# Encoder step: sparse attention, convolution, gated mixing and routed expert network

A Trainium2 kernel in Tile, and a series of changes to it. Each change is traced through the code, then its result is given.

The kernel projects 512 prompt and 64 sample tokens, picks attention keys with `select`, runs attention and a gated convolution, mixes them, and sends each token through routed experts before a closing layer norm. Matmuls run on the Tensor engine, many with operands split into high and low parts, into PSUM tiles of the tags `acc`, `trp`, `dot` and `fifth`. Weights and tokens stream through pools of tagged tiles: `big` has seven large slots, and the experts use six `ring` tiles of four pieces, in which expert j+4 replaces expert j. Tile places the semaphores and the slot waits, `issue_after` and, in some changes, manual dependencies add order, and a manual block schedules PE, DVE and Activation for the expert units. Expert outputs are accumulated in `z_d` in DRAM, and the last loop normalises its rows into `o["y"]`.

## The inputs

The reference program's inputs, by name, type and shape:

~~~text
x_prompt: float32 [1, 512, 1024]
x_sample: float32 [1, 64, 1024]
cache_k: float32 [1, 1, 128, 2, 128]
cache_v: float32 [1, 1, 128, 2, 128]
cache_idx_k: float32 [1, 1, 128, 64]
state_conv: float32 [1, 1, 30, 1024]
c_prompt: float32 [1, 1024]
c_sample: float32 [1, 1024]
w_ada: float32 [1, 1024, 6144]
b_ada: float32 [1, 6144]
w_in: float32 [1, 1024, 6216]
w_att_out: float32 [1, 1024, 1024]
w_dw: float32 [1, 31, 1024]
b_dw: float32 [1, 1024]
conv_ln_g: float32 [1, 1024]
conv_ln_b: float32 [1, 1024]
w_conv_out: float32 [1, 1024, 1024]
w_o: float32 [1, 1024, 1024]
ln1_g: float32 [1, 1024]
ln1_b: float32 [1, 1024]
w_group: float32 [1, 1024, 4]
b_group: float32 [1, 4]
w_router: float32 [1, 1024, 16]
b_router: float32 [1, 16]
w_gate_up: float32 [1, 16, 1024, 512]
w_down: float32 [1, 16, 256, 1024]
ln2_g: float32 [1, 1024]
ln2_b: float32 [1, 1024]
~~~

## The kernel

This version passes the check below. Parts that the changes do not touch are left out, as marked.

~~~python
import math
from contextlib import ExitStack, nullcontext
import numpy as np
import concourse.bass as bass
import concourse.tile as tile
from concourse import mybir
from concourse._compat import with_exitstack
F32 = mybir.dt.float32
F32R = mybir.dt.float32r
BF = mybir.dt.bfloat16
I32 = mybir.dt.int32
AF = mybir.ActivationFunctionType
OP = mybir.AluOpType
AX = mybir.AxisListType
D = 1024
KT = 8
SEQ = 512
DEC = 64
PAST = 128
T = SEQ + DEC
NT = 5
TS = [128, 128, 128, 128, 64]
NH = 8
HD = 128
NIN = 6216
C_Q, C_K, C_QI, C_KI, C_GLU, C_GL = 0, 1024, 1536, 2048, 2120, 4168
CW = 31
EXT = SEQ + 30 + DEC
NE = 16
DE = 256
ALPHA = 2.0 ** 0.25
EPS = 1e-5
NEG = -1e30
MARK = -3e38
KP, KS = 128, 48
OOB = 1 << 20
NFIX = 4
NVAR = NE - NFIX
NPAIR = 2
NSMALL = 6
NFULL = NVAR - NSMALL
NHALF = NSMALL // 2
NOV = 9
def dap(a, offset, ap):
    return bass.AP(tensor=a.tensor, offset=a.offset + offset, ap=ap)
def bc(a, n):
    return a[:, :, None].to_broadcast([a.shape[0], a.shape[1], n])
@with_exitstack
def encoder_step(ctx: ExitStack, tc: tile.TileContext, a, o):
    nc = tc.nc
    V, S, G, PE, SY = nc.vector, nc.scalar, nc.gpsimd, nc.tensor, nc.sync
    def scratch(name, shape, dt=F32):
        return nc.dram_tensor(name, shape, dt).ap()
# ... lines 54 to 58 left out
    cst = ctx.enter_context(tc.tile_pool(name="cst", bufs=1))
    wp = ctx.enter_context(tc.tile_pool(name="wp", bufs=3))
    big = ctx.enter_context(tc.tile_pool(name="big", bufs=7))
    psum = ctx.enter_context(tc.tile_pool(name="psum", bufs=5, space=bass.MemoryType.PSUM))
    def slot(shape, dt=F32, name="slot"):
        return big.tile(shape, dt, name=name, tag="slot", padded_shape=None)
    def acc(name="acc"):
        return psum.tile([128, 512], F32, name=name, tag="acc", bufs=3)
    def trp(name="trp"):
        return psum.tile([128, 512], F32, name=name, tag="trp", bufs=2)
    def dot(name="dot"):
        return psum.tile([128, 512], F32, name=name, tag="dot", bufs=2)
    def fifth(name="fifth"):
        return psum.tile([128, 512], F32, name=name, tag="fifth", bufs=1)
    misc_ctx = ExitStack()
    misc = misc_ctx.enter_context(tc.tile_pool(name="misc", bufs=2))
    jp = wp.tile([128, 128], I32, name="jp", tag="wraw", bufs=2)
    G.iota(jp, pattern=[[1, 128]], base=0, channel_multiplier=-1)
    ident = cst.tile([128, 128], F32, name="ident")
    V.tensor_scalar(ident, jp, 0.0, None, op0=OP.is_equal)
    tri = cst.tile([128, 128], BF, name="tri")
    V.tensor_scalar(tri, jp, 0.0, None, op0=OP.is_gt)
    onesb = cst.tile([128, 128], BF, name="onesb")
    V.memset(onesb, 1.0)
    onesm = misc.tile([128, 128], F32, name="onesm", bufs=1)
    V.memset(onesm, 1.0 / D)
    iota4 = cst.tile([128, 4], F32, name="iota4")
    G.iota(iota4, pattern=[[1, 4]], base=0, channel_multiplier=0, allow_small_or_imprecise_dtypes=True)
    epst = cst.tile([128, 1], F32, name="epst")
    V.memset(epst, EPS)
    bias0 = misc.tile([128, 128], F32, name="bias0", bufs=1)
    V.memset(bias0, 0.0)
    V.memset(bias0[0:64, 64:128], NEG)
    rq = misc.tile([128, NT, 64], F32, name="rq", bufs=1)
    ri = misc.tile([128, NT, 32], F32, name="ri", bufs=1)
    pay = cst.tile([128, NT, 2, 2], I32, name="pay")
    for j in range(2):
        G.iota(pay[:, :, j, 0], pattern=[[128, NT]], base=0, channel_multiplier=1)
    modT = misc.tile([128, 2, 16], F32, name="modT", bufs=1)
    vecT = misc.tile([128, 56], F32, name="vecT", bufs=1)
    dwT = misc.tile([128, KT, CW], F32, name="dwT", bufs=1)
    cT = misc.tile([128, KT, 32], F32, name="cT", bufs=1)
    kT = misc.tile([128, 2, 704], F32, name="kT", bufs=1)
    stT = misc.tile([128, KT, 30], F32, name="stT", bufs=1)
    wis = misc.tile([128, NT, 8], F32, name="wis", bufs=1)
    def wload(src, dst_shape, eng=None):
        raw = wp.tile(dst_shape, F32, name="wraw", tag="wraw", bufs=2)
        raw_load[0] = (eng or SY).dma_start(raw, src).ins
        return raw
    raw_load, split_copy = [None], [None]
    def split(raw, shape, tag="w", bufs=3):
        return split_into([wp.tile(shape, F32R, name=tag + p, tag=tag + p, bufs=bufs) for p in ("hi", "lo")], raw)
    def split_into(parts, raw):
        hi, lo = parts
        split_copy[0] = S.copy(hi, raw).ins
        V.tensor_tensor(lo, raw, hi, op=OP.subtract)
        return hi, lo
    def mm3(out, lh, ll, rh, rl, start, stop):
        PE.matmul(out, lh, rl, start=start, stop=False)
        PE.matmul(out, lh, rh, start=False, stop=False)
        PE.matmul(out, ll, rh, start=False, stop=stop)
    def sample_parts(xs, xh, xl):
        S.copy(xs[:, :, 0:DEC], xh[:, :, SEQ:T])
        S.copy(xs[:, :, DEC:128], xl[:, :, SEQ:T])
    def sample_product(p, k0, kstep, xs, wh, wl):
        for k in range(k0, k0 + kstep):
            if k == 0:
                PE.matmul(p, xs[:, k, :], wh[:, k - k0, :], start=True, stop=False)
            PE.matmul(p[0:DEC], xs[:, k, 0:DEC], wl[:, k - k0, :], start=False, stop=False)
            if k > 0:
                PE.matmul(p, xs[:, k, :], wh[:, k - k0, :], start=False, stop=k == KT - 1)
    def tokens_product(ps, k0, kstep, xh, xl, xs, wh, wl):
        def one(k, t):
            sl = slice(128 * t, 128 * t + 128)
# ... lines 133 to 137 left out
    vrow = misc.tile([56, 128], F32, name="vrow", tag="S", bufs=2)
# ... lines 139 to 171 left out
    def ada_part(c):
# ... lines 173 to 178 left out
        row = misc.tile([128, 128], F32, name="row1", tag="S", bufs=2)
        return row, V.tensor_copy(row, p[:, 0:128]).ins
    def mod_part(c, row):
# ... lines 182 to 193 left out
        return last
    def fm_step(ps, w, h, k, xh, xl, m=128):
        sl = slice(288 * h, 288 * h + 288)
        wh, wl = w
# ... lines 198 to 200 left out
    dwrs = [misc.tile([CW, 512], F32, name="dwr", tag="rl", bufs=2) for _ in range(2)]
    stcs = [misc.tile([30, 512], F32, name="stc", tag="lg", bufs=3) for _ in range(2)]
# ... lines 203 to 220 left out
    for b in range(2):
        xs = misc.tile([DEC, 512], F32, name="xs", tag="t576", bufs=2)
# ... lines 223 to 258 left out
        def product(self):
            k = self.done
            self.done += 1
            if k == 0:
                self.p = fifth(self.name)
            for j in range(4):
                PE.matmul(self.p[32 * j:32 * j + 32, :], cT[:, k, :], self.ws[k // 2][:, k % 2, 512 * j:512 * j + 512],
                          start=k == 0, stop=k == KT - 1, tile_position=(0, 32 * j))
# ... lines 267 to 274 left out
    def fm(src, ncols, c0, xh, xl, m=128):
        with tc.high_priority(offset=400):
            raw = wcols(src, ncols, c0, m)
            ada_next("load")
            with tc.issue_after(hlast):
                w = split(raw, [128, KT, m])
        ps = [acc(), acc()]
        ada_next("product")
        for h in range(2):
            for k in range(KT):
                fm_step(ps, w, h, k, xh, xl, m)
        return ps
# ... lines 287 to 289 left out
    def small_loads():
        G.dma_start(rq, a["rope_q"])
        G.dma_start(ri, a["rope_i"])
        oobt = misc.tile([128, 243], I32, name="oobt", tag="t576", bufs=2)
# ... lines 294 to 307 left out
    tails = misc.tile([128, KT, 2, 30], F32, name="tails", tag="lg", bufs=3)
# ... lines 309 to 320 left out
    def gate_sigmoid(pb):
        sg = misc.tile([128, T], F32, name="sg", tag="t576", bufs=2)
# ... lines 323 to 347 left out
    for j in range(4):
        c = (j % 2) * 512
        SRC = ((0, tA), (2, tB)) if j < 2 else ((1, tA), (3, tB))
# ... lines 351 to 357 left out
    for s in range(2):
        for b in range(2):
# ... lines 360 to 362 left out
            ncv = misc.tile([128, 512], F32, name="ncv", tag="S", bufs=2)
# ... lines 364 to 373 left out
    ckt = misc.tile([128, 384], F32, name="ckt", tag="S", bufs=2)
# ... lines 375 to 396 left out
    def rope(xv, rot, tb):
        half = rot // 2
        n, nh = xv.shape[0], xv.shape[1]
        t1 = misc.tile([128, nh, rot], F32, name="rp1", tag="rp1", bufs=1)
        t2 = misc.tile([128, nh, rot], F32, name="rp2", tag="rp2", bufs=1)
# ... lines 402 to 405 left out
    def rope_heads(x, n, nh, rot, tab):
        rope(x.rearrange("p (h d) -> p h d", h=nh), rot,
             lambda c0, w: tab[0:n, None, c0:c0 + w].to_broadcast([n, nh, w]))
    def turn(dst, src, t):
        if t < 4:
            PE.transpose(dst, src, ident)
        else:
            PE.matmul(dst, src, ident2, start=True, stop=True)
    def key_col(t):
        return 128 * t if t < 4 else SEQ + PAST
    ps = fm(a["w_in"], NIN, C_KI, hh, hl, 72)
    kif = misc.tile([128, T], F32, name="kif", tag="t576", bufs=2)
# ... lines 418 to 422 left out
    kip = misc.tile([128, 4, 128], F32, name="kip", tag="t576", bufs=2)
    kis = misc.tile([128, 1, 128], F32, name="kis", tag="S", bufs=2)
    for kv, t0, t1, n in ((kip, 0, 4, 128), (kis, 4, 5, DEC)):
# ... lines 426 to 432 left out
        for t in range(t0, t1):
            PE.transpose(pk[:, 128 * (t - t0):128 * (t - t0) + n], kv[0:n, t - t0, :], ident[0:n, 0:n])
        S.copy(kiT[:, key_col(t0):key_col(t0) + (t1 - t0 - 1) * 128 + n], pk[:, 0:(t1 - t0 - 1) * 128 + n])
    ps = tm(C_QI, 512, 2)
    for t in range(NT):
        n = TS[t]
        st = misc.tile([128, 512], F32, name="st", tag=("S", "rl")[t % 2], bufs=2)
        S.copy(st, ps[t])
        rope_heads(st, 128, 8, 16, ri[:, t, :])
        pk = trp("pqi")
        for i in range(4):
            turn(pk[:, 128 * i:128 * i + n], st[:, 128 * i:128 * i + 128], t)
        S.copy(qiT[:, :, 128 * t:128 * t + n], pk.rearrange("p (h t) -> p h t", h=4)[:, :, 0:n])
    def select(t):
        n, L, k0 = TS[t], (128 * (t + 1), 192)[t == 4], (0, SEQ)[t == 4]
        rounds = (KP, KS)[t == 4] // 8
        sc = misc.tile([128, L], F32, name=f"sc{t}", tag=f"sc{t}", bufs=1)
        for h in range(8):
            pr = slice(64 * (h % 2), 64 * (h % 2) + 64)
            pdt = dot("pdot")
            PE.matmul(pdt[0:n, 0:L], qiT[pr, h // 2, 128 * t:128 * t + n], kiT[pr, k0:k0 + L], start=True, stop=True)
            rl = misc.tile([128, 512], F32, name="rl", tag="rl", bufs=2)
            S.activation(rl[0:n, 0:L], pdt[0:n, 0:L], AF.Relu, scale=0.125)
            if h == 0:
                V.tensor_scalar(sc[0:n, 0:L], rl[0:n, 0:L], wis[0:n, t, 0:1], 0.0, op0=OP.mult, op1=OP.add)
            else:
                V.scalar_tensor_tensor(sc[0:n, 0:L], rl[0:n, 0:L], wis[0:n, t, h:h + 1], sc[0:n, 0:L],
                                       op0=OP.mult, op1=OP.add)
        if t < 4:
            V.memset(sc[0:64, L - 64:L], NEG)
        m8 = misc.tile([128, 8], F32, name="m8", tag="m8", bufs=2)
# ... lines 464 to 469 left out
    for t in range(NT):
        n = TS[t]
        st = misc.tile([128, 512], F32, name="stk", tag=("S", "rl")[t % 2], bufs=2)
# ... lines 473 to 476 left out
        else:
            S.copy(st, ps[t])
            V.tensor_tensor(st[0:n, 0:256], st[0:n, 0:256], st[64:128, 0:256], op=OP.add)
            V.tensor_tensor(vb, st[0:n, 256:512], st[64:128, 256:512], op=OP.add)
        rope_heads(st[0:n, 0:256], n, 2, 32, rq[:, t, :])
        for dst, src in ((o["k"], st[0:n, 0:256]), (o["v"], vb)):
            G.dma_start(dap(dst[0 if t < 4 else 1], (t % 4) * 128 * 256, [[256, n], [1, 256]]), src)
        pk = trp("pk")
        for g in range(2):
            PE.transpose(pk[:, 128 * g:128 * g + n], st[0:n, 128 * g:128 * g + 128], ident[0:n, 0:n])
        V.tensor_copy(kT[:, :, key_col(t):key_col(t) + n], pk[:, 0:256].rearrange("p (g t) -> p g t", g=2)[:, :, 0:n])
    for c in range(2):
        ps = tm(C_Q + 512 * c, 512, 2)
        for t in range(NT):
            n = TS[t]
            st = misc.tile([128, 512], F32, name="stq", tag=("S", "rl")[t % 2], bufs=2)
            S.copy(st, ps[t])
            rope_heads(st, 128, 4, 32, rq[:, t, :])
            pk = trp("pq")
            for i in range(4):
                turn(pk[:, 128 * i:128 * i + n], st[:, 128 * i:128 * i + 128], t)
            S.copy(qT[:, 4 * c:4 * c + 4, 128 * t:128 * t + n], pk.rearrange("p (h t) -> p h t", h=4)[:, :, 0:n])
    def conv(j):
        u = yT[:, j, :]
        ue = misc.tile([128, EXT], F32, name="ue", tag="ue", bufs=2)
        S.copy(ue[:, 0:SEQ], u[:, 0:SEQ])
        S.copy(ue[:, SEQ:SEQ + 30], stT[:, j, :])
        S.copy(ue[:, SEQ + 30:EXT], u[:, SEQ:T])
        y = misc.tile([128, EXT], F32, name="y", tag="yac", bufs=2)
        S.activation(y[:, 0:1], ue[:, 0:1], AF.Identity, bias=bdw[:, j:j + 1], scale=0.0)
# ... lines 507 to 517 left out
    ysum = misc.tile([128, T], F32, name="ysum", tag="sum", bufs=1)
# ... lines 519 to 527 left out
    def conv_ln():
        mean = misc.tile([128, T], F32, name="mean", tag="yac", bufs=2)
        colmean(mean, ysum, S.copy)
        vsum = misc.tile([128, T], F32, name="vsum", tag="sum", bufs=1)
        for j in range(KT):
            V.tensor_tensor(yT[:, j, :], yT[:, j, :], mean, op=OP.subtract)
            sq = misc.tile([128, T], F32, name="sq", tag="ue", bufs=2)
# ... lines 535 to 539 left out
        rstd = misc.tile([128, T], F32, name="rstd", tag="yac", bufs=2)
        colmean(rstd, vsum, lambda d, p: S.activation(d, p, AF.Sqrt, bias=epst))
        V.reciprocal(rstd, rstd)
        for j in range(KT):
            V.tensor_tensor(yT[:, j, :], yT[:, j, :], rstd, op=OP.mult)
            S.activation(yT[:, j, :], yT[:, j, :], AF.Silu, bias=clb[:, j:j + 1], scale=clg[:, j:j + 1])
    oh = slot([128, NH, T], F32R, name="oh")
    ol = slot([128, NH, T], F32R, name="ol")
    SCL = HD ** -0.5
    def softmax(pl, bias, L):
        lg = misc.tile([128, 512], F32, name="lg", tag="lg", bufs=3)
        sm = misc.tile([128, 4], F32, name="sm", tag="sm", bufs=4)
        V.tensor_tensor_reduce(lg[:, 0:L], pl[:, 0:L], bias[:, 0:L], -SCL, 3e38, OP.add, OP.min, sm[:, 0:1])
        S.activation(lg[:, 0:L], lg[:, 0:L], AF.Exp, bias=sm[:, 0:1], scale=-1.0, accum_out=sm[:, 1:2])
        V.reciprocal(sm[:, 2:3], sm[:, 1:2])
        S.activation(lg[:, 0:L], lg[:, 0:L], AF.Copy, scale=sm[:, 2:3])
        return lg
    def att_prompt(t):
        L = 128 * (t + 1)
        for g in range(2):
            po = fifth("po")
            for hh_ in range(4):
                h = 4 * g + hh_
                pl = dot("pl")
                PE.matmul(pl[:, 0:L], qT[:, h, 128 * t:128 * t + 128], kT[:, g, 0:L], start=True, stop=True)
                lg = softmax(pl, bias[t], L)
                pp = trp("pp")
                for kb in range(t + 1):
                    PE.transpose(pp[:, 128 * kb:128 * kb + 128], lg[:, 128 * kb:128 * kb + 128], ident)
                pT = misc.tile([128, 512], F32, name="pT", tag="S", bufs=2)
                S.copy(pT[:, 0:L], pp[:, 0:L])
                for kb in range(t + 1):
                    PE.matmul(po[:, 128 * hh_:128 * hh_ + 128], vtm[:, kb, 128 * g:128 * g + 128],
                              pT[:, 128 * kb:128 * kb + 128], start=kb == 0, stop=kb == t)
            pov = po.rearrange("p (h t) -> p h t", h=4)
            dst = (slice(None), slice(4 * g, 4 * g + 4), slice(128 * t, 128 * t + 128))
            S.copy(oh[dst], pov)
            V.tensor_tensor(ol[dst], pov, oh[dst], op=OP.subtract)
    def att_sample():
        for g in range(2):
            po = fifth("pos")
            for hp in range(2):
                h = 4 * g + 2 * hp
                pl = dot("pls")
                qs = misc.tile([128, 2, DEC], F32, name="qs", tag="S", bufs=2)
# ... lines 585 to 590 left out
                pT = misc.tile([128, 512], F32, name="pTs", tag="S", bufs=2)
# ... lines 592 to 599 left out
            S.copy(oh[dst], pov)
            V.tensor_tensor(ol[dst], pov, oh[dst], op=OP.subtract)
    bias[1] = select(1)
    bias[2] = select(2)
    att_prompt(0)
    conv_ln()
    bias[4] = select(4)
    twice = G.dma_start(bias[4][64:128, 0:192], bias[4][0:64, 0:192]).ins
    bias[3] = select(3)
    att_prompt(1)
    att_sample()
    att_prompt(2)
    with tc.issue_after(twice):
        for s in range(2):
            G.dma_start(dap(o["y"][s], 0, [[D, (SEQ, DEC)[s]], [1, D]]), dap(a["ln2_b"], 0, [[0, (SEQ, DEC)[s]], [1, D]]))
    att_prompt(3)
    def gate_logits(m):
        pg = fm(a["w_in"], NIN, C_GL + 128 * m, hh, hl)
        sg = misc.tile([128, T], F32, name="glg", tag="t576", bufs=2)
        for h in range(2):
            S.activation(sg[:, 288 * h:288 * h + 288], pg[h][:, 0:288], AF.Tanh, scale=0.5)
        G.dma_start(gates_d[m], sg)
    for m in range(16):
        gate_logits(m)
    yh = slot([128, KT, T], F32R, name="yh")
    yl = slot([128, KT, T], F32R, name="yl")
    with tc.high_priority():
        for j in range(KT):
            S.copy(yh[:, j, :], yT[:, j, :])
# ... lines 629 to 632 left out
    def gate(m):
        gt = misc.tile([128, T], F32, name="gt", tag="t576", bufs=2)
# ... lines 635 to 653 left out
    late = ctx.enter_context(tc.tile_pool(name="late", bufs=2))
    def brow(dst, src, off, eng=G):
        eng.dma_start(dst, dap(src, off, [[0, 128], [1, D]]))
    with tc.issue_after(gate_loads[9]):
        wrt = late.tile([128, KT, 20], F32, name="wrt", tag="wrt", bufs=1)
        brt = late.tile([128, 20], F32, name="brt", bufs=1)
# ... lines 660 to 663 left out
        gbr = late.tile([32, 128], F32, name="gbr", tag="hT", bufs=2)
# ... lines 665 to 668 left out
    GS = [rows1[:, 2, :], rows1[:, 3, :]]
    pgb = trp("pgb")
    PE.transpose(pgb[:, 0:32], gbr, ident[0:32, 0:32])
    ones = late.tile([128, 128], F32, name="ones", bufs=1)
    V.memset(ones, 1.0)
    gbT = late.tile([128, 2, 2, KT], F32, name="gbT", bufs=1)
    V.tensor_copy(gbT, pgb[:, 0:32].rearrange("p (v s k) -> p v s k", v=2, s=2))
    bw = late.tile([128, 2, 20], F32, name="bw", tag="bw", bufs=1)
    wrs = late.tile([128, KT, 20], F32, name="wrs", tag="wrs", bufs=1)
# ... lines 678 to 682 left out
    brs = late.tile([128, 2, 20], F32, name="brs", bufs=1)
# ... lines 684 to 688 left out
    xn4 = late.tile([128, D], F32, name="xn4", bufs=1)
    xn = [xn03[:, t, :] for t in range(4)] + [xn4]
    def residual(t, pst, c):
        n, s = TS[t], int(t == 4)
        cs = slice(512 * c, 512 * c + 512)
        tt = late.tile([128, 512], F32, name="rt", tag="rt", bufs=1)
# ... lines 695 to 698 left out
    def stats(src, n):
        bs = late.tile([128, 2, 6], F32, name="bs", tag="bs", bufs=2)
        for c in range(2):
            V.bn_stats(bs[0:n, c, :], src[0:n, 512 * c:512 * c + 512])
        mv = late.tile([128, 4], F32, name="mv", tag="mv", bufs=NT)
        V.bn_aggr(mv[0:n, 0:2], bs[0:n])
        S.activation(mv[0:n, 2:3], mv[0:n, 1:2], AF.Sqrt, bias=epst[0:n])
        V.reciprocal(mv[0:n, 2:3], mv[0:n, 2:3])
        return mv[0:n, 0:1], mv[0:n, 2:3]
    tok1 = late.tile([128, NT], F32, name="tok1", bufs=1)
    G.iota(tok1, pattern=[[128, NT]], base=1, channel_multiplier=1, allow_small_or_imprecise_dtypes=True)
    iota128 = late.tile([128, 128], F32, name="iota128", bufs=1)
    G.iota(iota128, pattern=[[1, 128]], base=0, channel_multiplier=0, allow_small_or_imprecise_dtypes=True)
    rlog = late.tile([128, NT, 20], F32, name="rlog", bufs=1)
    V.memset(rlog[64:128, 4, :], 0.0)
    normed, trs, turned_rows = [], [], [None]
    def ln1(t):
        n, s = TS[t], int(t == 4)
        mean, rs = stats(xn[t], n)
        nm = late.tile([128, 1], F32, name="nm", tag="nm", bufs=2)
        normed.append((V.scalar_tensor_tensor(nm[0:n], mean, -1.0, rs, op0=OP.mult, op1=OP.mult).ins,
                       S.activation(xn[t][0:n], xn[t][0:n], AF.Identity, bias=nm[0:n], scale=rs).ins))
        h2T = wp.tile([128, KT, 128], F32, name="h2T", tag="wraw", bufs=2)
        for b in range(2):
            ph = trp("ph2")
            for i in range(4):
                k = 4 * b + i
                tr = PE.transpose(ph[:, 128 * i:128 * i + n], xn[t][0:n, 128 * k:128 * k + 128], ident[0:n, 0:n]).ins
            turned_rows[0] = S.copy(h2T[:, 4 * b:4 * b + 4, 0:n], ph.rearrange("p (k t) -> p k t", k=4)[:, :, 0:n]).ins
        trs.append(tr)
        pr = dot("prt")
        for k in range(KT):
            PE.matmul(pr[0:n, 0:20], h2T[:, k, 0:n], routers[s][:, k, :], start=k == 0, stop=k == KT - 1)
        V.tensor_tensor(rlog[0:n, t, :], pr[0:n, 0:20], brs[0:n, s, :], op=OP.add)
    def h2_rows(t):
        n, s = TS[t], int(t == 4)
        h2 = late.tile([128, D], F32, name="h2", tag="h2", bufs=2)
        with tc.issue_after(normed[-1][0]):
            V.tensor_tensor(h2[0:n], xn[t][0:n], GS[s][0:n], op=OP.mult)
        G.dma_start(dap(h2_d, t * 128 * D, [[D, n], [1, D]]), h2[0:n], accum_op=OP.add)
    ms = late.tile([128, KT, 128], F32R, name="ms", tag="ohr", bufs=1)
# ... lines 740 to 758 left out
    for k0 in range(0, KT, 2):
        with tc.high_priority():
            raw = wload(dap(a["w_o"], k0 * 128 * D + 512, [[D, 128], [128 * D, 2], [1, 512]]), [128, 2, 512])
            if k0 == 0:
                wo.append(split_into([late.tile([128, 2, 512], F32R, name="wo", tag="xg", bufs=2) for _ in range(2)], raw))
            else:
                wo.append(split(raw, [128, 2, 512]))
            wo_loads.append(raw_load[0])
    axr = late.tile([128, D], F32, name="axr", tag="row0", bufs=1)
    gr1 = late.tile([128, D], F32, name="gr1", bufs=1)
    with tc.issue_after(wo_loads[-1]):
        for s in range(2):
            brow(GS[s], rows_d, (2 + s) * D)
        brow(axr, rows_d, 8 * D)
        brow(gr1, rows_d, 5 * D)
    ax_sums = []
    def ax_rows(t, behind):
        n = TS[t]
        with tc.issue_after(behind):
            (G if t > 1 else V).tensor_tensor(xn[t][0:n], xn[t][0:n], axr[0:n], op=OP.mult)
            ax_sums.append(G.dma_start(dap(z_d, t * 128 * D, [[D, n], [1, D]]), xn[t][0:n], accum_op=OP.add).ins)
    mb = late.tile([128, NT + 1, 16], BF, name="mb", bufs=1)
    mp = late.tile([128, NT + 1, 16], BF, name="mp", bufs=1)
    V.memset(mp[:, 0, :], 0.0)
    gd = late.tile([128, NT, 4], F32, name="gd", bufs=1)
    m12 = late.tile([128, NT, 2], F32, name="m12", bufs=1)
    slt = late.tile([128, NT, 2], I32, name="slt", bufs=1)
    Ej = late.tile([128, 2, NT, 16], F32, name="Ej", bufs=1)
    pid = fifth("pid")
    def route(t0, t1):
        nt = t1 - t0
        R = rlog[:, t0:t1, :]
        def rt(shape, name, dt=F32):
            return late.tile([128] + shape, dt, name=name, tag=name, bufs=1)
# ... lines 793 to 809 left out
        E = Ej[:, :, t0:t1, :]
# ... lines 811 to 851 left out
    for t in range(NT):
# ... lines 853 to 855 left out
        if t == 4:
            with tc.issue_after(trs[1]):
                for k0 in range(0, KT, 2):
                    sample_product(po, k0, 2, ms, *wo[k0 // 2])
        else:
            for k in range(KT):
# ... lines 862 to 864 left out
        ln1(t)
        if 0 < t < 4:
            h2_rows(t - 1)
            if t < 3:
                ax_rows(t - 1, normed[-1][0])
    ohr = late.tile([128, 2, NT, 128], F32R, name="ohr", tag="ohr", bufs=1)
    route(0, 3)
    h2_rows(3)
    route(3, NT)
    h2_rows(4)
    ise = late.tile([128, NE], F32, name="ise", bufs=1)
    idt = late.tile([128, NE], I32, name="idt", bufs=1)
    sel = late.tile([128, 2, NE], F32, name="sel", bufs=1)
    def token_columns(src, e0, e1):
        V.tensor_scalar(ise[:, e0:e1], src, 0.0, float(OOB), op0=OP.is_equal, op1=OP.mult)
        last = V.scalar_tensor_tensor(idt[:, e0:e1], src, -1.0, ise[:, e0:e1], op0=OP.add, op1=OP.add).ins
        V.tensor_scalar(sel[:, 1, e0:e1], src, float(SEQ), None, op0=OP.is_gt)
        V.tensor_scalar(sel[:, 0, e0:e1], sel[:, 1, e0:e1], -1.0, 1.0, op0=OP.mult, op1=OP.add)
        return last
    routed = token_columns(pid[:, 0:NFIX], 0, NFIX)
    pids = late.tile([128, 2, NVAR], F32, name="pids", tag="bw", bufs=1)
    V.tensor_copy(pids[:, 0, :], pid[:, NFIX:NE])
    for t in range(2, NT):
        ax_rows(t, routed)
    w12 = late.tile([128, NT, 2], F32, name="w12", bufs=1)
    gex = late.tile([128, NT, 4], F32, name="gex", bufs=1)
    gw = late.tile([128, NT], F32, name="gw", bufs=1)
    S.activation(gex, gd, AF.Exp)
    V.tensor_reduce(gw, gex, axis=AX.X, op=OP.add)
    V.tensor_tensor(w12[:, :, 1], m12[:, :, 1], m12[:, :, 0], op=OP.subtract)
    weighed = S.activation(w12[:, :, 1], w12[:, :, 1], AF.Exp).ins
    V.tensor_scalar(w12[:, :, 0], w12[:, :, 1], 1.0, None, op0=OP.add)
    V.tensor_tensor(gw, gw, w12[:, :, 0], op=OP.mult)
# ... lines 898 to 906 left out
    wsl = late.tile([128, NFIX], F32, name="wsl", bufs=1)
    V.tensor_copy(wsl, pwt[:, 0:NFIX])
    V.tensor_copy(pids[:, 1, :], pwt[:, NFIX:NE])
    with tc.issue_after(routed):
# ... lines 911 to 914 left out
        key = late.tile([128, NVAR], F32, name="key", bufs=1)
        V.scalar_tensor_tensor(key, pn[:, NFIX:NE], 16.0, i12, op0=OP.mult, op1=OP.subtract)
        M = late.tile(vshape, F32, name="M", tag="wrs", bufs=1)
        Mt = late.tile(vshape, F32, name="Mt", tag="wrt", bufs=1)
        V.tensor_tensor(M, key[:, None, :].to_broadcast(vshape), bc(key, NVAR), op=OP.is_gt)
        place = late.tile([128, NVAR], F32, name="place", bufs=1)
# ... lines 921 to 925 left out
        cols = late.tile([128, 2, NVAR], F32, name="cols", bufs=1)
        rank = late.tile([128, NVAR], F32, name="rank", bufs=1)
# ... lines 928 to 930 left out
        order = late.tile([128, NVAR + NPAIR], I32, name="order", bufs=1)
# ... lines 932 to 934 left out
        G.dma_start(cols[64:128, :, NFULL:NFULL + NHALF], cols[0:64, :, NFULL + NHALF:NVAR])
    xg = [late.tile([128, D], F32, name="xg", tag=tag, bufs=2) for tag in ("h2", "h2", "xg")]
    for x in xg:
        G.memset(x, 0.0)
    ring = []
    def piece(j, i):
        r, i = divmod((6 * j + i) % 24, 4)
        while len(ring) <= r:
            ring.append(slot([128, 4, D], name="ring"))
        return ring[r][:, i, :]
    def load_gate_up(e, c, dst, eng=SY):
        if isinstance(e, int):
            src = dap(a["w_gate_up"], (e * D + 256 * c) * 512, [[512, 128], [128 * 512, 2], [1, 512]])
        else:
            src = a["w_gate_up"][0, bass.ds(e, 1), 256 * c:256 * c + 256].rearrange("o (k p) n -> p (o k) n", p=128)
        return eng.dma_start(dst.rearrange("p (k n) -> p k n", k=2), src).ins
    def load_down(e, k, dst):
        if isinstance(e, int):
            src = dap(a["w_down"], (e * DE + 128 * k) * D, [[D, 128], [1, D]])
        else:
            src = a["w_down"][0, bass.ds(e, 1), 128 * k:128 * k + 128].rearrange("o p n -> p (o n)")
        SY.dma_start(dst, src)
    def load_first(j):
        for c in range(4):
            load_gate_up(j, c, piece(j, c))
        for k in range(2):
            load_down(j, k, piece(j, 4 + k))
# ... lines 962 to 966 left out
    def next_split(raw, fourth=False):
# ... lines 968 to 970 left out
        return split_into([late.tile([128, 2, 512], F32R, name="gs", tag=tag, bufs=1) for tag in ("xn4", "ohr")], raw)
    def gather(b, ids):
        x = xg[b % 3]
        ga = G.indirect_dma_start(out=x, out_offset=None, in_=h2_d, in_offset=bass.IndirectOffsetOnAxis(ap=ids[0], axis=0),
# ... lines 975 to 977 left out
    def rows_in(b, whole=False):
        x = xg[b % 3]
        xh, xl = xhl[:, b % 2, 0], xhl[:, b % 2, 1]
        if whole:
            xwhole[b] = wp.tile([128, KT, 128], F32, name="xw", tag="whi", bufs=3)
        for q in range(2):
            pt = trp("pxt")
            for i in range(4):
                k = 4 * q + i
                PE.transpose(pt[:, 128 * i:128 * i + 128], x[:, 128 * k:128 * k + 128], ident)
            pv_ = pt.rearrange("p (k t) -> p k t", k=4)
            if whole:
                S.copy(xwhole[b][:, 4 * q:4 * q + 4, :], pv_)
                continue
            S.copy(xh[:, 4 * q:4 * q + 4, :], pv_)
            V.tensor_tensor(xl[:, 4 * q:4 * q + 4, :], pv_, xh[:, 4 * q:4 * q + 4, :], op=OP.subtract)
# ... lines 994 to 1003 left out
    def hidden(p, w):
        hm = late.tile([128, DE], F32, name="hm", tag="hm", bufs=3)
        S.activation(hm, p[:, 0:DE], AF.Silu)
        V.scalar_tensor_tensor(hm, hm, w, p[:, DE:2 * DE], op0=OP.mult, op1=OP.mult)
        return hm
    def turned(hm):
# ... lines 1010 to 1012 left out
        hT = late.tile([128, 2, 128], F32, name="hT", tag="hT", bufs=2)
        S.copy(hT, pt[:, 0:256].rearrange("p (k t) -> p k t", k=2))
        return hT
    def gate_row(s0, s1):
        y = wp.tile([128, D], F32, name="yo", tag="wraw", bufs=2) if len(scatters) % 3 else \
            late.tile([128, D], F32, name="yo", tag="xg", bufs=2)
        S.activation(y, gr1, AF.Copy, scale=s1)
        V.scalar_tensor_tensor(y, gr0, s0, y, op0=OP.mult, op1=OP.add)
        return y
# ... lines 1022 to 1034 left out
    def add_rows(y, pd_, ids):
        for c in range(2):
            cs = slice(512 * c, 512 * c + 512)
            V.tensor_tensor(y[:, cs], y[:, cs], pd_[c], op=OP.mult)
        for i, idx in enumerate(ids):
            half = slice(128 // len(ids) * i, 128 // len(ids) * (i + 1))
            sc = G.indirect_dma_start(out=z_d, out_offset=bass.IndirectOffsetOnAxis(ap=idx[0:128 // len(ids)], axis=0),
                                      in_=y[half], in_offset=None, bounds_check=T - 1, oob_is_err=False, compute_op=OP.add)
        scatters.append(sc.ins)
    gr0 = late.tile([128, D], F32, name="gr0", tag="row0", bufs=1)
    with tc.issue_after(weighed):
        brow(gr0, rows_d, 4 * D, S)
    with tc.issue_after(routed):
        fl = late.tile([1, 5, 16], F32, name="fl", bufs=1)
        for m in range(5):
            V.tensor_scalar(fl[:, m, :], pn[0:1, 0:16], 128.0 * m if m else 64.0, None, op0=OP.is_gt)
    ovi = late.tile([1, 2 * NOV + 1], I32, name="ovi", bufs=1)
    def overflow():
        few = late.tile([1, 2, NVAR], F32, name="few", bufs=1)
        V.tensor_scalar(few[:, 0], place[0:1], float(NFULL), None, op0=OP.is_ge)
        V.tensor_scalar(few[:, 1], place[0:1], float(NPAIR), None, op0=OP.is_ge)
        yield
        V.memset(fl[:, 0, 0:NFIX], 0.0)
        V.tensor_tensor(fl[:, 0:2, NFIX:NE], few, fl[:, 0:2, NFIX:NE], op=OP.mult)
        yield
        fl1 = fl.rearrange("p m e -> p (m e)")
        pf = fifth("pflag")
        PE.matmul(pf[0:80, 0:1], fl1, ones[0:1, 0:1], start=True, stop=True)
        flc = late.tile([80, 1], BF, name="flc", bufs=1)
        V.tensor_copy(flc, pf[0:80, 0:1])
        code = late.tile([1, 80], F32, name="code", bufs=1)
        G.iota(code, pattern=[[-1, 80]], base=80, channel_multiplier=0, allow_small_or_imprecise_dtypes=True)
        V.tensor_tensor(code, code, fl1, op=OP.mult)
        yield
        pf = fifth("pbefore")
        PE.matmul(pf[0:1, 0:80], flc, tri[0:80, 0:80], start=True, stop=True)
        hits = late.tile([1, NOV, 80], BF, name="hits", tag="rt", bufs=1)
        V.tensor_tensor(hits, pf[0:1, None, 0:80].to_broadcast([1, NOV, 80]), bc(iota128[0:1, 0:NOV], 80), op=OP.is_equal)
        yield
        V.tensor_tensor(hits, hits, code[:, None, :].to_broadcast([1, NOV, 80]), op=OP.mult)
        yield
        ovf = late.tile([1, 2, NOV], F32, name="ovf", bufs=1)
        V.tensor_reduce(ovf[:, 0], hits, axis=AX.X, op=OP.add)
        yield
        V.tensor_scalar(ovf[:, 0], ovf[:, 0], -1.0, 80.0, op0=OP.mult, op1=OP.add)
        V.tensor_copy(ovi[:, NOV:2 * NOV], ovf[:, 0])
        V.tensor_scalar(ovi[:, NOV:2 * NOV], ovi[:, NOV:2 * NOV], 15, None, op0=OP.bitwise_and)
        yield
        V.tensor_scalar(ovf[:, 1], ovf[:, 0], 16.0, None, op0=OP.is_lt)
        V.scalar_tensor_tensor(ovf[:, 1], ovf[:, 0], 3.0, ovf[:, 1], op0=OP.mult, op1=OP.add)
        V.tensor_copy(ovi[:, 0:NOV], ovf[:, 1])
        yield
        V.tensor_reduce(few[:, 0, 0:1], fl1, axis=AX.X, op=OP.add)
        V.tensor_copy(ovi[:, 2 * NOV:], few[:, 0, 0:1])
    scat = []
    def table():
        V.tensor_copy(pay.bitcast(F32)[:, :, :, 1], w12)
        for t, j in [(t, j) for t in range(NT) for j in range(2)]:
            n = TS[t]
            with tc.issue_after(gathers[2]), tc.issue_after(ax_sums[-1]):
                st = G.indirect_dma_start(out=ids_d, out_offset=bass.IndirectOffsetOnAxis(ap=slt[0:n, t, j:j + 1], axis=0),
                                          in_=pay[0:n, t, j, :], in_offset=None)
            for other in scat:
                tc.declare_no_dep(st.ins, other.ins, reason="every slot is given to one row")
            scat.append(st)
    def place_ids(c, eng=SY):
        ido = late.tile([128, 2], I32, name="ido", tag="ido", bufs=NPAIR)
        eng.dma_start(ido, ids_d.rearrange("(c p) d -> c p d", p=64)[bass.ds(c, 2)].rearrange("o p d -> (o p) d"))
        so = late.tile([128, 2], F32, name="so", tag="so", bufs=NPAIR)
        V.tensor_copy(so[:, 0:1], ido[:, 0:1])
        V.tensor_scalar(so[:, 1:2], so[:, 0:1], float(SEQ), None, op0=OP.is_ge)
        V.tensor_scalar(so[:, 0:1], so[:, 1:2], -1.0, 1.0, op0=OP.mult, op1=OP.add)
        return [ido[:, 0:1]], ido.bitcast(F32)[:, 1:2], so[:, 0:1], so[:, 1:2]
# ... lines 1108 to 1112 left out
        pass
    plan = [[u] for u in range(NFIX)]
    nxt_ = {"h": 0, "m": NPAIR, "s": NFULL}
    for kind in "mhhsmmmss":
        r = nxt_[kind]
        nxt_[kind] += 1
        plan.append([NFIX + r] + ([NFIX + r + NHALF] if kind == "s" else []))
    units, nb = [], 0
    for es in plan:
# ... lines 1122 to 1125 left out
        if NFIX <= es[0] < NFIX + NPAIR:
            x.blocks.append((nb, None))
            nb += 1
        units.append(x)
# ... lines 1130 to 1142 left out
    def number(x):
        if x.e is None:
            x.e = SY.value_load(order[0:1, x.order:x.order + 1], min_val=NFIX, max_val=NE - 1)
        return x.e
    def follow_gate_up(x, c):
        if x.j + 4 < NE:
            n = experts[x.j + 4]
            n.gate_up.append(piece(n.j, c))
            load_gate_up(number(n), c, n.gate_up[c])
    def follow_down(x):
        if x.j + 4 < NE:
            n = experts[x.j + 4]
            for k in range(2):
                n.down.append(piece(n.j, 4 + k))
                load_down(number(n), k, n.down[k])
    steps = [(x, c) for x in units for c in range(4) if len(x.experts) == 1]
    room = {False: 3, True: 1}
    owed = [0]
    def split_ahead():
        while steps and len(steps[0][0].experts[0].gate_up) > steps[0][1]:
            x, c = steps[0]
            fourth = room[False] <= owed[0]
            if not room[fourth]:
                return
            steps.pop(0)
            room[fourth] -= 1
            x.parts.append([next_split(x.experts[0].gate_up[c], fourth)])
            x.sets.append(fourth)
            follow_gate_up(x.experts[0], c)
    def gather_next():
        n = len(gathers)
        for x in units:
            for b, ar in x.blocks:
                if b == n:
                    return gather(b, ar[0])
    def first_loads(j):
        for c in range(4):
            if j == 3 and c >= 2:
                load_gate_up(j, c, piece(j, c), S)
            else:
                load_gate_up(j, c, piece(j, c))
        for k in range(2):
            load_down(j, k, piece(j, 4 + k))
    ends = {}
    for x in units:
        x.parts, x.sets = [], []
    LA = 2
    load_first(2)
    for _ in range(3):
        gather_next()
    table()
    with tc.manual_schedule(engines={mybir.EngineType.PE, mybir.EngineType.DVE, mybir.EngineType.Activation}):
        first_loads(3)
        with tc.issue_after(routed):
            split_ahead()
        rows_in(0)
        pend, over = [], overflow()
        def product(p):
            p.y = gate_row(p.ar[2], p.ar[3])
            p.pd = down(p.hT, p.dns)
            for y in p.experts:
                y.left -= 1
                if y.left == 0:
                    follow_down(y)
            add_rows(p.y, p.pd, p.ar[0])
        for u, x in enumerate(units):
            if u == 2:
                for y in units:
                    i = y.es[0] - NFIX
                    if 0 <= i < NPAIR:
# ... lines 1213 to 1227 left out
            nxt = units[u + 1].blocks[0][0] if u + 1 < len(units) else None
            def step(c, p, last=True):
                if c == 0:
                    p.pg = acc("pg")
                if len(x.experts) == 1:
                    gate_up(p.pg, p.b, c, x.parts[c])
                else:
                    gate_up(p.pg, p.b, c, [y.gate_up[c] for y in x.experts])
                    for y in x.experts:
                        follow_gate_up(y, c)
                if c == 3:
                    p.hm = hidden(p.pg, p.ar[1])
                if u > NFIX and not (u + c) % 2:
                    next(over, None)
                if last:
                    freed(c)
# ... lines 1244 to 1259 left out
            def turn_next(i):
                if i < len(pend):
                    pend[i].hT = turned(pend[i].hm)
            def product_next(i):
                if i < len(pend):
                    product(pend[i])
# ... lines 1266 to 1277 left out
            else:
# ... lines 1279 to 1287 left out
                product_next(1)
                step(2, p, False)
                step(3, p, False)
                rows(nxt)
                step(2, q)
                step(3, q)
            pend = blocks
        rows3 = slot([128, D], name="rows3")
        brow(rows3, a["ln2_g"], 0, SY)
        for i in range(len(pend)):
            turn_next(i)
            product_next(i)
    nvals = nc.values_load_multi_w_load_instructions(ovi[0:1, 2 * NOV:2 * NOV + 1], min_val=0, max_val=NOV,
                                                     skip_runtime_bounds_check_because="bounded by the counts")[1]
    with tc.For_i(0, nvals[0], 1) as i:
        ev = SY.value_load(ovi[0:1, bass.ds(i + NOV, 1)], min_val=0, max_val=15)
        cv = SY.value_load(ovi[0:1, bass.ds(i, 1)], min_val=0, max_val=240)
        ids, w, s0, s1 = place_ids(cv)
        gather(0, ids)
        rows_in(0)
        wt = [slot([128, 4, D], name="wt") for _ in range(2)]
        pg = acc("pg")
        for c in range(4):
# ... lines 1311 to 1313 left out
            load_down(ev, k, wt[1][:, k, :])
        y = gate_row(s0, s1)
        add_rows(y, down(turned(hidden(pg, w)), [[wt[1][:, k, :] for k in range(2)]]), ids)
    def act_stats(src, n):
        mv = late.tile([128, 4], F32, name="mv", tag="mv", bufs=NT)
        jk = slot([128, D], name="jk")
        S.activation(jk[0:n], src[0:n], AF.Copy, scale=1.0 / D, accum_out=mv[0:n, 0:1])
        V.tensor_scalar(mv[0:n, 3:4], mv[0:n, 0:1], -1.0, None, op0=OP.mult)
        S.activation(jk[0:n], src[0:n], AF.Square, bias=mv[0:n, 3:4], accum_out=mv[0:n, 1:2])
        S.activation(mv[0:n, 2:3], mv[0:n, 1:2], AF.Sqrt, bias=epst[0:n], scale=1.0 / D)
        V.reciprocal(mv[0:n, 2:3], mv[0:n, 2:3])
        return mv[0:n, 0:1], mv[0:n, 2:3]
    for t in range(NT):
        n, s = TS[t], int(t == 4)
        zt = slot([128, D], name="zt")
        SY.dma_start(zt[0:n], dap(z_d, t * 128 * D, [[D, n], [1, D]]))
        if t == 3:
            mean, rs = act_stats(zt, n)
        else:
            with tc.high_priority():
                mean, rs = stats(zt, n)
        if t == 0:
            nm = late.tile([128, 1], F32, name="nm", tag="nm", bufs=2)
            V.scalar_tensor_tensor(nm[0:n], mean, -1.0, rs, op0=OP.mult, op1=OP.mult)
            S.activation(zt[0:n], zt[0:n], AF.Identity, bias=nm[0:n], scale=rs)
            G.tensor_tensor(zt[0:n], zt[0:n], rows3[0:n], op=OP.mult)
        else:
            V.scalar_tensor_tensor(zt[0:n], zt[0:n], mean, rows3[0:n], op0=OP.subtract, op1=OP.mult)
            S.activation(zt[0:n], zt[0:n], AF.Copy, scale=rs)
        G.dma_start(dap(o["y"][s], (t % 4) * 128 * D, [[D, n], [1, D]]), zt[0:n], accum_op=OP.add)
_INS = ["x_prompt", "x_sample", "cache_k", "cache_v", "cache_idx_k", "state_conv", "c_prompt", "c_sample",
        "w_ada", "b_ada", "w_in", "w_att_out", "w_dw", "b_dw", "conv_ln_g", "conv_ln_b", "w_conv_out", "w_o",
        "ln1_g", "ln1_b", "w_group", "b_group", "w_router", "b_router", "w_gate_up", "w_down", "ln2_g", "ln2_b"]
_OUTS = [("y", (1, 512, 1024)), ("y", (1, 64, 1024)),
         ("k", (1, 1, 512, 2, 128)), ("v", (1, 1, 512, 2, 128)), ("idx_k", (1, 1, 512, 64)), ("conv", (1, 1, 30, 1024)),
# ... lines 1349 to 1359 left out
def kernel(**inputs):
# ... lines 1361 to 1369 left out
    for name, x in ins.items():
        arrays[f"in_{name}_dram"] = x
        a[name] = nc.dram_tensor(f"in_{name}_dram", x.shape, _mybir.dt.from_np(x.dtype), kind="ExternalInput").ap()
    for i, (key, shape) in enumerate(_OUTS):
        o.setdefault(key, []).append(
            nc.dram_tensor(f"out_{i}_dram", shape, _mybir.dt.float32, kind="ExternalOutput").ap())
# ... lines 1376 to 1380 left out
~~~

## The check

Each version is built for the chip and then run in the instruction-level simulator with its race detector on. The run must end, and the outputs must be finite and agree with the reference within bounds. A version can fail by a data race (a PSUM bank conflict among them), a semaphore race, a deadlock, NaN or inf, wrong values, a read of memory that it has not written, or a refusal by the build. The simulator fills memory that was never written with NaN and refuses most reads of bytes that still belong to an earlier tile. Tile gives a tile its slot at its first write; tiles of one tag take their slots in the order in which the code first writes them, while other ready work may be reordered; a deadlock over slots is found when the kernel is built.

## Change 1, to the kernel above

~~~diff
--- before.py
+++ after.py
@@ -443,6 +443,7 @@
         for i in range(4):
             turn(pk[:, 128 * i:128 * i + n], st[:, 128 * i:128 * i + 128], t)
         S.copy(qiT[:, :, 128 * t:128 * t + n], pk.rearrange("p (h t) -> p h t", h=4)[:, :, 0:n])
+    bank_read = [None]
     def select(t):
         n, L, k0 = TS[t], (128 * (t + 1), 192)[t == 4], (0, SEQ)[t == 4]
         rounds = (KP, KS)[t == 4] // 8
@@ -490,7 +491,8 @@
         for t in range(NT):
             n = TS[t]
             st = misc.tile([128, 512], F32, name="stq", tag=("S", "rl")[t % 2], bufs=2)
-            S.copy(st, ps[t])
+            read = S.copy(st, ps[t]).ins
+            bank_read[0] = read if t == 3 else bank_read[0]
             rope_heads(st, 128, 4, 32, rq[:, t, :])
             pk = trp("pq")
             for i in range(4):
@@ -549,7 +551,8 @@
     def softmax(pl, bias, L):
         lg = misc.tile([128, 512], F32, name="lg", tag="lg", bufs=3)
         sm = misc.tile([128, 4], F32, name="sm", tag="sm", bufs=4)
-        V.tensor_tensor_reduce(lg[:, 0:L], pl[:, 0:L], bias[:, 0:L], -SCL, 3e38, OP.add, OP.min, sm[:, 0:1])
+        bank_read[0] = V.tensor_tensor_reduce(lg[:, 0:L], pl[:, 0:L], bias[:, 0:L], -SCL, 3e38, OP.add, OP.min,
+                                              sm[:, 0:1]).ins
         S.activation(lg[:, 0:L], lg[:, 0:L], AF.Exp, bias=sm[:, 0:1], scale=-1.0, accum_out=sm[:, 1:2])
         V.reciprocal(sm[:, 2:3], sm[:, 1:2])
         S.activation(lg[:, 0:L], lg[:, 0:L], AF.Copy, scale=sm[:, 2:3])
@@ -609,9 +612,6 @@
     att_prompt(1)
     att_sample()
     att_prompt(2)
-    with tc.issue_after(twice):
-        for s in range(2):
-            G.dma_start(dap(o["y"][s], 0, [[D, (SEQ, DEC)[s]], [1, D]]), dap(a["ln2_b"], 0, [[0, (SEQ, DEC)[s]], [1, D]]))
     att_prompt(3)
     def gate_logits(m):
         pg = fm(a["w_in"], NIN, C_GL + 128 * m, hh, hl)
@@ -1113,7 +1113,7 @@
         pass
     plan = [[u] for u in range(NFIX)]
     nxt_ = {"h": 0, "m": NPAIR, "s": NFULL}
-    for kind in "mhhsmmmss":
+    for kind in "mhhsmsmsm":
         r = nxt_[kind]
         nxt_[kind] += 1
         plan.append([NFIX + r] + ([NFIX + r + NHALF] if kind == "s" else []))
@@ -1292,8 +1292,9 @@
                 step(2, q)
                 step(3, q)
             pend = blocks
-        rows3 = slot([128, D], name="rows3")
-        brow(rows3, a["ln2_g"], 0, SY)
+        rows3 = slot([128, 2, D], name="rows3")
+        brow(rows3[:, 0], a["ln2_g"], 0, SY)
+        brow(rows3[:, 1], a["ln2_b"], 0, SY)
         for i in range(len(pend)):
             turn_next(i)
             product_next(i)
@@ -1314,9 +1315,9 @@
             load_down(ev, k, wt[1][:, k, :])
         y = gate_row(s0, s1)
         add_rows(y, down(turned(hidden(pg, w)), [[wt[1][:, k, :] for k in range(2)]]), ids)
+    jk = slot([128, D], name="jk")
     def act_stats(src, n):
         mv = late.tile([128, 4], F32, name="mv", tag="mv", bufs=NT)
-        jk = slot([128, D], name="jk")
         S.activation(jk[0:n], src[0:n], AF.Copy, scale=1.0 / D, accum_out=mv[0:n, 0:1])
         V.tensor_scalar(mv[0:n, 3:4], mv[0:n, 0:1], -1.0, None, op0=OP.mult)
         S.activation(jk[0:n], src[0:n], AF.Square, bias=mv[0:n, 3:4], accum_out=mv[0:n, 1:2])
@@ -1327,20 +1328,10 @@
         n, s = TS[t], int(t == 4)
         zt = slot([128, D], name="zt")
         SY.dma_start(zt[0:n], dap(z_d, t * 128 * D, [[D, n], [1, D]]))
-        if t == 3:
-            mean, rs = act_stats(zt, n)
-        else:
-            with tc.high_priority():
-                mean, rs = stats(zt, n)
-        if t == 0:
-            nm = late.tile([128, 1], F32, name="nm", tag="nm", bufs=2)
-            V.scalar_tensor_tensor(nm[0:n], mean, -1.0, rs, op0=OP.mult, op1=OP.mult)
-            S.activation(zt[0:n], zt[0:n], AF.Identity, bias=nm[0:n], scale=rs)
-            G.tensor_tensor(zt[0:n], zt[0:n], rows3[0:n], op=OP.mult)
-        else:
-            V.scalar_tensor_tensor(zt[0:n], zt[0:n], mean, rows3[0:n], op0=OP.subtract, op1=OP.mult)
-            S.activation(zt[0:n], zt[0:n], AF.Copy, scale=rs)
-        G.dma_start(dap(o["y"][s], (t % 4) * 128 * D, [[D, n], [1, D]]), zt[0:n], accum_op=OP.add)
+        mean, rs = stats(zt, n) if t == 0 else act_stats(zt, n)
+        V.scalar_tensor_tensor(zt[0:n], zt[0:n], mean, rows3[0:n, 0], op0=OP.subtract, op1=OP.mult)
+        V.scalar_tensor_tensor(zt[0:n], zt[0:n], rs, rows3[0:n, 1], op0=OP.mult, op1=OP.add)
+        SY.dma_start(dap(o["y"][s], (t % 4) * 128 * D, [[D, n], [1, D]]), zt[0:n])
 _INS = ["x_prompt", "x_sample", "cache_k", "cache_v", "cache_idx_k", "state_conv", "c_prompt", "c_sample",
         "w_ada", "b_ada", "w_in", "w_att_out", "w_dw", "b_dw", "conv_ln_g", "conv_ln_b", "w_conv_out", "w_o",
         "ln1_g", "ln1_b", "w_group", "b_group", "w_router", "b_router", "w_gate_up", "w_down", "ln2_g", "ln2_b"]
~~~

The change drops the early `ln2_b` fill of `o["y"]`, adds the bias from `rows3[:, 1]` before a plain store, hoists `jk`, records `bank_read`, and reorders the expert units. Two things are to be checked: whether every `ring` piece is loaded and released in an order the new `plan` can follow, and whether each `o["y"]` row is stored once, complete, with `rows3` and `jk` holding their slots.

Both strings of kinds hold four `m`, two `h` and three `s`, so `plan` names the same sixteen experts. Numbered by `j` along the new plan, they run 0 to 3, then 4, 5, 6, (7, 8), 9, (10, 11), 12, (13, 14), 15. `piece` works modulo 24, so expert j+4 takes the six pieces of expert j. Its loads come from `follow_gate_up`, called after the split or step that reads the piece, and from `follow_down` at `y.left == 0`. A unit holds at most two experts, so j stands in an earlier unit than j+4; every wait points back to the first four experts.

The closing loop stores 128 rows for `t` 0 to 3 and 64 for `t == 4`, one `SY.dma_start` each without `accum_op`, so nothing needs the dropped fill. `rows3` takes 8 KiB per partition, in slots that also serve 16 KiB `ring` tiles, and nothing before this loop reads it. `rows3`, one `jk` and five `zt` make seven, which is `bufs=7`. `bank_read` adds no edge.

Verdict: it passes the check.

Result: the version passed the check.

## Change 2, to the kernel above

~~~diff
--- before.py
+++ after.py
@@ -609,10 +609,9 @@
     att_prompt(1)
     att_sample()
     att_prompt(2)
-    with tc.issue_after(twice):
-        for s in range(2):
-            G.dma_start(dap(o["y"][s], 0, [[D, (SEQ, DEC)[s]], [1, D]]), dap(a["ln2_b"], 0, [[0, (SEQ, DEC)[s]], [1, D]]))
     att_prompt(3)
+    def out_rows(t):
+        return dap(o["y"][t // 4], t % 4 * 128 * D, [[D, TS[t]], [1, D]])
     def gate_logits(m):
         pg = fm(a["w_in"], NIN, C_GL + 128 * m, hh, hl)
         sg = misc.tile([128, T], F32, name="glg", tag="t576", bufs=2)
~~~

The change removes the two DMAs that copy `ln2_b` into `o["y"]` and defines a helper, `out_rows`, that returns an output tile's rows. Two things are to be checked: whether `o["y"]` holds `ln2_b` in every row when the closing `accum_op=OP.add` stores reach it, and whether nothing else depended on the removed DMAs or on their place behind `twice`.

The removed DMAs wrote `ln2_b` over 512 rows of `o["y"][0]` and 64 rows of `o["y"][1]`. The writer that remains is the closing loop's `G.dma_start(dap(o["y"][s], (t % 4) * 128 * D, [[D, n], [1, D]]), zt[0:n], accum_op=OP.add)`. The Trainium skill's page "DMA: Bandwidth & Descriptors" states that an accumulating DMA reads its destination and writes it later. For `t` 0 to 3 it covers rows 0 to 511, and for `t == 4` the 64 sample rows, so the first access to every element of `y` is a read of memory that no line has written.

`twice` is still issued as the copy inside `bias[4]`, nothing printed reads `o["y"]` earlier, and `out_rows` has no caller. That place holds.

The simulator fills the unwritten rows with NaN, and NaN plus a finite `zt` is NaN, so all of both `y` outputs are lost. On a chip the sum would start from whatever HBM held, and `ln2_b` would be missing as well.

Verdict: it produces NaN or inf.

Result: the version produced NaN or inf.

~~~text
output 0 (1, 512, 1024): relative error nan (under 2e-2 is asked for); farthest at (0, 0, 0): nan for -29.976308822631836; 524288 of 524288 elements are not finite
output 1 (1, 64, 1024): relative error nan (under 2e-2 is asked for); farthest at (0, 0, 0): nan for -44.74842071533203; 65536 of 65536 elements are not finite
output 2 (1, 1, 512, 2, 128): relative error 3.566e-07 (under 2e-2 is asked for); farthest at (0, 0, 301, 0, 51): -2.5767908096313477 for -2.5767884254455566
output 3 (1, 1, 512, 2, 128): relative error 3.561e-07 (under 2e-2 is asked for); farthest at (0, 0, 331, 0, 67): -1.9380278587341309 for -1.9380302429199219
output 4 (1, 1, 512, 64): relative error 3.535e-07 (under 2e-2 is asked for); farthest at (0, 0, 23, 59): 2.125812292098999 for 2.125814199447632
[cut]
~~~

## Change 3, on top of change 1

~~~diff
--- before.py
+++ after.py
@@ -449,11 +449,19 @@
         rounds = (KP, KS)[t == 4] // 8
         sc = misc.tile([128, L], F32, name=f"sc{t}", tag=f"sc{t}", bufs=1)
         for h in range(8):
-            pr = slice(64 * (h % 2), 64 * (h % 2) + 64)
-            pdt = dot("pdot")
-            PE.matmul(pdt[0:n, 0:L], qiT[pr, h // 2, 128 * t:128 * t + n], kiT[pr, k0:k0 + L], start=True, stop=True)
+            if h % 2 == 0:
+                pds = [dot("pdot"), dot("pdot")]
+                mm = []
+                for i in range(2):
+                    pr = slice(64 * i, 64 * i + 64)
+                    with tc.issue_after(mm[0]) if i else nullcontext():
+                        mm.append(PE.matmul(pds[i][0:n, 0:L], qiT[pr, h // 2, 128 * t:128 * t + n], kiT[pr, k0:k0 + L],
+                                            start=True, stop=True).ins)
+                tc.add_manual_dep(mm[0], bank_read[0].name,
+                                  mybir.DependencyInfo(mybir.DependencyClass.Sync, mybir.DependencyReason.DATA),
+                                  reason="both of the banks are free")
             rl = misc.tile([128, 512], F32, name="rl", tag="rl", bufs=2)
-            S.activation(rl[0:n, 0:L], pdt[0:n, 0:L], AF.Relu, scale=0.125)
+            bank_read[0] = S.activation(rl[0:n, 0:L], pds[h % 2][0:n, 0:L], AF.Relu, scale=0.125).ins
             if h == 0:
                 V.tensor_scalar(sc[0:n, 0:L], rl[0:n, 0:L], wis[0:n, t, 0:1], 0.0, op0=OP.mult, op1=OP.add)
             else:
~~~

The change issues the `select` score matmuls in pairs into two `dot` banks, the first waiting for the read recorded in `bank_read[0]`. Two things are to be checked: whether that recorded read can always finish without the matmul that waits for it, so both `dot` slots come free, and whether each Relu reads the `pds` bank holding its own head's scores.

`dot` has `bufs=2`, and each pair takes both slots. Before `select(1)`, `bank_read[0]` is the `S.copy(st, ps[t])` at `t == 3`. Inside `select` it is the Relu of the preceding odd head, and for `select(4)` it is the last `V.tensor_tensor_reduce` of `att_prompt(0)`. Each reads a bank filled by a matmul earlier in the code. A Relu replaces the record only after both matmuls of its pair are issued, so the edge of `mm[0]` always points backwards. Heads 2 and 3 wait for the Relu of head 1, and the Relus of heads 0 and 1 are the reads that free the two slots. The `issue_after` edge puts `mm[1]` behind `mm[0]`.

For even `h`, `i` 0 and 1 take rows 0 to 63 and 64 to 127, and `h // 2` is the same for both heads. `pds` is replaced only at even `h`, so `pds[h % 2]` holds head `h`. Each tile is 128 by 512 fp32, one 2 KiB bank, so these two row tiles never write one bank at the same time, which the Trainium skill's page "PSUM — Partial Sum Buffer" forbids.

Verdict: it passes the check.

Result: the version passed the check.
